# A change to a kernel

A Trainium2 kernel in raw Bass. Each change is traced through the code before it is run; then its result is given, and at the end why.

## The inputs

From the reference program:

~~~python
D_MODEL = 1024
BATCH = 1
SEQ = 1024
DEPTH = 1
DEC_BATCH = 8
DEC_SEQ = 1
PAST_LEN = 256
PAGE_SIZE = 128
HEAD_DIM = 64
DIL_PAIRS = ((128, 1), (512, 4), (2048, 16))
N_DIL = 3
H_G = D_MODEL // 256
N_A_HEADS = N_DIL * H_G
H_B = D_MODEL // 128
A_W = N_A_HEADS * HEAD_DIM
B_W = H_B * HEAD_DIM
N_IN = 3 * A_W + 3 * B_W + 2 * D_MODEL
BLK = 128
Q_BLK = 128
ALIBI_MAX = 8.0
SB_BIAS_INIT = -6.0
N_GROUPS = 4
E_PER = 8
N_EXPERTS = N_GROUPS * E_PER
TOP_K = 2
D_EXPERT = D_MODEL // 2
PLE_DIM = 256
EPS = 1e-6
kernel_name = 'dilated_stickbreak_hmoe_decoder_step'
_drawn_inputs = setup_inputs
def setup_inputs(seed: int = 0) -> dict:
    key = jax.random.key(seed)
    ks = iter(jax.random.split(key, 40))
    nrm = lambda shape, scale: jax.random.normal(next(ks), shape, jnp.float32) * scale
    gain = lambda shape: 1.0 + nrm(shape, 0.02)
    n_pages = PAST_LEN // PAGE_SIZE
    used = DEC_BATCH * n_pages
    n_pool = used + max(1, used // 4)
    page_table = jax.random.permutation(next(ks), n_pool)[:used].reshape(DEC_BATCH, n_pages).astype(jnp.int32)
    return {
        'x_prompt': nrm((BATCH, SEQ, D_MODEL), 1.0),
        'x_sample': nrm((DEC_BATCH, DEC_SEQ, D_MODEL), 1.0),
        'cache_win1': nrm((DEPTH, DEC_BATCH, min(DIL_PAIRS[0][0], PAST_LEN), 2, H_G, HEAD_DIM), 1.0),
        'cache_win2': nrm((DEPTH, DEC_BATCH, min(DIL_PAIRS[1][0], PAST_LEN), 2, H_G, HEAD_DIM), 1.0),
        'cache_win3': nrm((DEPTH, DEC_BATCH, min(DIL_PAIRS[2][0], PAST_LEN), 2, H_G, HEAD_DIM), 1.0),
        'cache_sb': nrm((DEPTH, n_pool, PAGE_SIZE, 2, H_B, HEAD_DIM), 1.0),
        'page_table': page_table,
        'p_prompt': nrm((DEPTH, BATCH, SEQ, PLE_DIM), 1.0),
        'p_sample': nrm((DEPTH, DEC_BATCH, DEC_SEQ, PLE_DIM), 1.0),
        'g_mix': gain((DEPTH, D_MODEL)),
        'w_in': nrm((DEPTH, D_MODEL, N_IN), D_MODEL ** -0.5),
        'w_oa': nrm((DEPTH, H_G * HEAD_DIM, D_MODEL), (H_G * HEAD_DIM) ** -0.5),
        'w_ob': nrm((DEPTH, B_W, D_MODEL), B_W ** -0.5),
        'b_sb': SB_BIAS_INIT + nrm((DEPTH, H_B), 0.5),
        'w_out': nrm((DEPTH, D_MODEL, D_MODEL), D_MODEL ** -0.5),
        'g_moe': gain((DEPTH, D_MODEL)),
        'w_rg': nrm((DEPTH, D_MODEL, N_GROUPS), D_MODEL ** -0.5),
        'b_rg': nrm((DEPTH, N_GROUPS), 0.01),
        'w_re': nrm((DEPTH, D_MODEL, N_GROUPS * E_PER), D_MODEL ** -0.5),
        'b_re': nrm((DEPTH, N_GROUPS * E_PER), 0.01),
        'w_up': nrm((DEPTH, N_EXPERTS, D_MODEL, D_EXPERT), D_MODEL ** -0.5),
        'w_gate': nrm((DEPTH, N_EXPERTS, D_MODEL, D_EXPERT), D_MODEL ** -0.5),
        'w_down': nrm((DEPTH, N_EXPERTS, D_EXPERT, D_MODEL), D_EXPERT ** -0.5),
        'g_ple': gain((DEPTH, D_MODEL)),
        'w_pg': nrm((DEPTH, D_MODEL, D_MODEL), D_MODEL ** -0.5),
        'w_pp': nrm((DEPTH, PLE_DIM, D_MODEL), PLE_DIM ** -0.5),
        'g_final': gain((D_MODEL,)),
    }
def setup_inputs(seed=0):
    import zlib
    import numpy as np
    out = dict(_drawn_inputs(seed))
    spreads = {}
    factors = {'g_mix': 2.838,
     'b_sb': 2.972,
     'b_rg': 24.183,
     'b_re': 13.815,
     'g_ple': 59.159,
     'g_final': 7.838,
     'cache_sb': 8.0,
     'g_moe': 3.97}
    for name, (base, spread) in spreads.items():
        noise = np.random.default_rng([zlib.crc32(name.encode()), seed]).standard_normal(out[name].shape)
        drawn = base * np.exp(spread * noise) if base else spread * noise
        out[name] = __import__('jax').numpy.asarray(drawn.astype(out[name].dtype))
    for name, factor in factors.items():
        out[name] = (out[name] * factor).astype(out[name].dtype)
    return out
~~~

## The kernel

This version passes the check below. Parts that the changes do not touch are left out, as marked.

~~~python
from contextlib import ExitStack
import concourse.bass as bass
from concourse import mybir
F32 = mybir.dt.float32
F32R = mybir.dt.float32r
I32 = mybir.dt.int32
ALU = mybir.AluOpType
ACT = mybir.ActivationFunctionType
AX = mybir.AxisListType.X
P = 128
D = 1024
KD = D // P
SEQ = 1024
DEC = 8
NT = SEQ + DEC
QT = SEQ // P
TT = QT + 1
HD = 64
N_DIL, H_G, H_B = 3, 4, 8
DIL = ((128, 1), (512, 4), (2048, 16))
A_W = N_DIL * H_G * HD
B_W = H_B * HD
QKV = 3 * A_W + 3 * B_W
N_IN = QKV + 2 * D
CHUNKS = QKV // P
CA, CB = A_W // P, B_W // P
# ... lines 27 to 41 left out
NB = MAXBLK + MAXBLK % 2
# ... lines 43 to 47 left out
SLOPES = [2.0 ** (-8.0 * (h + 1) / (N_DIL * H_G)) for h in range(N_DIL * H_G)]
def need(eng, sem, value):
    if not isinstance(value, int) or value > 0:
        eng.wait_ge(sem, value)
# ... lines 52 to 69 left out
class Ahead:
    def __init__(self, g, hold, sem):
        flat2 = g["u2"][:, :, :].rearrange("p t d -> p (t d)")
        u = g["u"][:, :, :].rearrange("p k n -> p (k n)")
        GW = H_G * HD
        HALF = 2 * DEC * GW
# ... lines 76 to 78 left out
        self.kq = hold("c_kq", [P, DEC, self.PG, B_W])
        flat = self.kq[:, :, :, :].rearrange("p b x n -> p (b x n)")
        by_token = lambda t: t.rearrange("p (x b n) -> p x b n", x=2, b=DEC)
# ... lines 82 to 87 stand in the diff
        self.ek_in = [sem(f"e_k_in{b}") for b in range(DEC)]
        self.gw_in = [sem(f"g_w_in{j}") for j in range(2)]
        self.pages = g["cache_sb"].rearrange("a n k c h d -> (a n) k c (h d)")
        self.tok = g["ztok"][SEQ:NT, :]
# ... lines 92 to 110 left out
def norm_and_project(nc, g, x_of):
    ctx = ExitStack()
    with ctx:
# ... lines 114 to 121 stand in the diff
        zd = flat2[0:DEC, TT * D - 2 * P:TT * D].rearrange("p (b n) -> p b n", b=2)
        turn_ps = [ctx.enter_context(nc.psum_tensor(f"p_turn{j}", [P, KD, P], F32)) for j in range(2)]
# ... lines 124 to 131 left out
        acc_full, zc_full, tail_full, tail_read, tp_full, zk_full, wh_full, wl_full, uh_full, ul_full = map(sem, (
# ... lines 133 to 146 left out
        uh, ul, ident, zT, ztok = g["uh"], g["ul"], g["ident"], g["zT"], g["ztok"]
        win_v = g["w_in"].rearrange("a (k p) n -> p (a k) n", p=P)
        zt_v = ztok[0:SEQ, :].rearrange("(t p) n -> p t n", p=P)
        block = ctx.enter_context(nc.Block())
        PASSES = CHUNKS // 2
        QUERIES = (CA + CB) // 2
        KEPT = PASSES - QUERIES
# ... lines 154 to 169 left out
        def final(it):
            return isinstance(it, int) and it == PASSES - 1
# ... lines 172 to 174 left out
        def _(sp):
# ... lines 176 to 190 left out
            def ahead(n):
# ... lines 192 to 205 left out
                if n == 3:
# ... lines 207 to 210 left out
                    for x in range(N_DIL):
                        a.query(sp, x, a.kq_in)
                        a.own_row(sp, a.Q, 0, x, a.kq_in)
# ... lines 214 to 219 stand in the diff
                pe.wait_ge(zc_full, it * 2 * NSPLIT + (b + 1) * NSPLIT)
                for n, (t0, m) in enumerate(GROUPS if kept else ()):
                    need(pe, zk_full, it * 4 + (2 * b + n - 1 - 4 * QUERIES))
# ... lines 223 to 225 left out
                need(pe, tail_read, it * 2 + (b - 1))
                if not (final(it) and b == 1):
                    pe.wait_ge(zc_full, it * 2 * NSPLIT + (b + 1) * NSPLIT + 1)
                pe.transpose(tail[b], zc[:, b, SEQ:NT], ident[:, :]).then_inc(tail_full, 1)
            def chunk_part(b, s, ks):
                t = slice(s * NS, (s + 1) * NS)
                for k in ks:
                    last = products(pe, acc[b * NSPLIT + s][:, 0:NS], wh[:, b, k, :], wl[:, b, k, :],
# ... lines 234 to 243 left out
            def first_chunks():
# ... lines 245 to 248 left out
                for n, (s, b, h) in enumerate(parts):
# ... lines 250 to 252 left out
                    if h == 0:
                        pe.wait_ge(wl_full, b + 1)
# ... lines 255 to 259 left out
            def step(it, shift, kept):
# ... lines 261 to 264 left out
                for b in range(2):
                    need(pe, zc_full, (it - 1) * 2 * NSPLIT + (b + 1) * NSPLIT)
                    need(pe, tail_read, it * 2 + (b - 2))
                    pe.wait_ge(wl_full, it * 2 + (b + 1))
# ... lines 269 to 277 left out
        def _(act):
            def cut(it, b):
                act.wait_ge(w_in[b], it * 16 + 16)
                if isinstance(it, int) and it == 1:
                    act.wait_ge(acc_full, 2 * NSPLIT - 1 + b)
                else:
                    need(act, acc_full, (it - 1) * 2 * NSPLIT + (b + 1) * NSPLIT)
                act.activation(wh[:, b, :, :], w[:, b, :, :], ACT.Copy).then_inc(wh_full, 1)
# ... lines 286 to 299 left out
            for t in range(TT):
# ... lines 301 to 305 left out
                act.activation(uh[:, :, t * P:t * P + r], turn_ps[t % 2][:, :, 0:r], ACT.Copy).then_inc(uh_full, 1)
                if t in (1, 2):
                    cut(0, t - 1)
            def step(it, shift, kept):
                for b in range(2):
                    need(act, tail_full, it * 2 + (b - 1))
                    need(act, z_out[b], it * 16)
                    for s in range(NSPLIT):
# ... lines 314 to 316 left out
                            act.wait_ge(acc_full, it * 2 * NSPLIT + (b * NSPLIT + s + 1))
                        act.activation(zc[:, b, s * NS:(s + 1) * NS], acc[b * NSPLIT + s][:, 0:NS],
# ... lines 319 to 324 stand in the diff
                                  zc[:, b, :]).then_inc(z_out[b], 16)
            each_pass(act, step)
            for b in range(2):
                act.wait_ge(z_out[b], PASSES * 16)
        @block.vector
        def _(dve):
            def cut(it, b):
                dve.wait_ge(wh_full, it * 2 + (b + 1))
                dve.tensor_tensor(wl[:, b, :, :], w[:, b, :, :], wh[:, b, :, :], ALU.subtract).then_inc(wl_full, 1)
# ... lines 334 to 349 left out
            def low(t):
                r, at = rows(t), slice(t * P, t * P + rows(t))
                dve.wait_ge(uh_full, t + 1)
                dve.tensor_tensor(ul[:, :, at], turn_ps[t % 2][:, :, 0:r], uh[:, :, at], ALU.subtract).then_inc(ul_full, 1)
# ... lines 354 to 357 left out
            for t in range(TT + 1):
# ... lines 359 to 369 left out
                if t in (2, 3):
                    cut(0, t - 2)
            def step(it, shift, kept):
# ... lines 373 to 378 stand in the diff
                        need(dve, k_out[b], it * 16)
                    for n, (t0, m) in enumerate(GROUPS if kept else ()):
                        dve.wait_ge(tp_full, it * 4 + (2 * b + n + 1 - 4 * QUERIES))
                        dve.tensor_copy(zk[:, b, t0:t0 + m, :], tp[n][:, :, :]).then_inc(zk_full, 1)
                    dve.wait_ge(tail_full, it * 2 + (b + 1))
                    dve.tensor_copy(zd[:, b, :], tail[b]).then_inc(tail_read, 1)
            each_pass(dve, step)
        @block.gpsimd
        def _(pool):
# ... lines 388 to 390 left out
                               base=0, pattern=[[-1, P]], channel_multiplier=1).then_inc(g["ident_set"], 1)
# ... lines 392 to 398 stand in the diff
                        pool.dma_start(zt_v[:, :, at], zk[:, b, :, :]).then_inc(k_out[b], 16)
                    pool.wait_ge(tail_read, it * 2 + (b + 1))
                    pool.dma_start(ztok[SEQ:NT, at], zd[:, b, :]).then_inc(k_out[b], 16)
# ... lines 402 to 406 left out
        p_, x = (it, j - lag) if j >= lag else (it - 1, j - lag + size)
# ... lines 408 to 419 left out
def window_rows(g):
    ztok = g["ztok"]
    GW = H_G * HD
# ... lines 423 to 431 left out
def stick_and_gates(nc, g, c0):
    ctx = ExitStack()
    with ctx:
        sb = lambda n, s, d=F32: ctx.enter_context(nc.sbuf_tensor(n, s, d))
        sem = lambda n: ctx.enter_context(nc.semaphore(n))
# ... lines 437 to 441 left out
        AB, KB, HALF = 7, 4, 512
# ... lines 443 to 446 left out
        CHUNK = M * NSPLIT
# ... lines 448 to 450 left out
        bias = (g["opening"]["bias"], sb("s_bias", [P, 2]))
# ... lines 452 to 457 left out
        gw = g["opening"]["gw"]
        gwh = sb("s_g_wh", [P, 2, KD, P], F32R)
        gwl = sb("s_g_wl", [P, 2, KD, P], F32R)
        gate = g["spare"]
        S = ps("s_S", [P, 2, HALF])
# ... lines 463 to 471 left out
        gw_in = g["opening"]["gw_in"]
        g_out = g["stick_out"]
        gwh_full, gwl_full, acc_full, gate_full = map(sem, ("s_wh_full", "s_wl_full", "s_acc_full", "s_gate_full"))
        ident, zT, ztok, obT, uh, ul, gT = (g[n] for n in ("ident", "zT", "ztok", "obT", "uh", "ul", "gT"))
# ... lines 476 to 508 left out
        ahead = CHUNK
# ... lines 510 to 518 left out
        def _(sp):
# ... lines 520 to 526 left out
            def load_gate(c):
                need(sp, gwl_full, c)
                sp.dma_start(gw[:, :, :], win_v[:, :, QKV + (c0 + c) * P:QKV + (c0 + c + 1) * P]).then_inc(gw_in, 16)
# ... lines 530 to 546 left out
        def _(pe):
# ... lines 548 to 579 left out
            def gates(m0, m1):
                for m in range(m0, m1):
# ... lines 582 to 587 left out
                    kk, part = divmod(x, 3)
# ... lines 589 to 606 left out
        def _(act):
            def cut(c):
                act.wait_ge(gw_in, 16 * (c + 1))
                need(act, acc_full, (c - 1) * NSPLIT)
                act.activation(gwh[:, c % 2, :, :], gw[:, :, :], ACT.Copy).then_inc(gwh_full, 1)
# ... lines 612 to 621 left out
            for s in range(LAST + 1):
# ... lines 623 to 630 left out
                if s < U and piece(s // 2, s % 2) > 0:
                    st, c = divmod(s, 2)
                    p_, n = st // QT, piece(st, c)
                    cols = slice(c * HALF, c * HALF + n)
                    if st % QT == 0 and c == 0:
                        act.wait_ge(minus_full, p_ + 1)
                    for b in range(2):
# ... lines 638 to 641 left out
                        act.activation(keep[:, u % KB, cols], S[:, b, 0:n], ACT.Sigmoid, scale=-SCALE,
                                       bias=minus[:, p_ % 2, b:b + 1]).then_inc(sig_full, 1)
                        if c == 0 and u >= AB:
                            act.wait_ge(tp_full, first[u - AB] + count[u - AB])
                        act.activation(take[:, u % AB, cols], S[:, b, 0:n], ACT.Sigmoid, scale=SCALE,
                                       bias=bias[p_ % 2][:, b:b + 1]).then_inc(sig_full, 1)
# ... lines 648 to 670 left out
        def _(dve):
            def cut(c):
                dve.wait_ge(gwh_full, c + 1)
                dve.tensor_tensor(gwl[:, c % 2, :, :], gw[:, :, :], gwh[:, c % 2, :, :],
                                  ALU.subtract).then_inc(gwl_full, 1)
# ... lines 676 to 679 left out
            for s in range(LAST + 1):
# ... lines 681 to 694 left out
                if live(s, TURN):
# ... lines 696 to 699 left out
                    dve.tensor_tensor(aT[:, u % 2, t0 * P:(t0 + m) * P], tp[(first[u] + count[u] - 1) % 2][:, 0:m * P],
                                      seen[:, HALF - m * P:HALF], ALU.mult).then_inc(edge_read, 1)
# ... lines 702 to 707 left out
def dilated(nc, g):
    ctx = ExitStack()
    with ctx:
        sb = lambda n, s, d=F32: ctx.enter_context(nc.sbuf_tensor("d_" + n, s, d))
        sem = lambda n: ctx.enter_context(nc.semaphore("d_" + n))
# ... lines 713 to 715 left out
        UNITS = 2 * QT
        TOTAL = PAIRS * UNITS
        HALF = SEQ // 2
        BAND = 2 * P
# ... lines 720 to 742 left out
        START = [sum(width(y) for y in range(u)) for u in range(UNITS + 1)]
# ... lines 744 to 768 left out
        v = sb("v", [P, N_DIL, QT, P])
        boh = sb("boh", [P, CB, NT], F32R)
        bol = sb("bol", [P, CB, NT], F32R)
        woh = sb("woh", [P, 2, CB, P], F32R)
        wol = sb("wol", [P, 2, CB, P], F32R)
        wo = g["m_w"]
        kept_y = g["spare"]
        row = sb("row", [P, 2, START[UNITS]])
        pT = sb("pT", [P, 2, 2, 512])
        bias = sb("bias", [P, H_G, N_DIL, BAND])
        acc = sb("acc", [P, PAIRS, SEQ])
        inv = sb("inv", [P, PAIRS, SEQ])
# ... lines 781 to 784 left out
        total = sb("total", [P, PAIRS, 2, QT])
        mrows = sb("mrows", [ROWS, PAIRS, 2, P])
        drows = sb("drows", [ROWS, PAIRS, 2, P])
        dist = row[:, 0, 0:BAND].bitcast(I32)
        rest = row[:, 0, BAND:2 * BAND].bitcast(I32)
        off = row[:, 1, 0:N_DIL * BAND].rearrange("p (x n) -> p x n", x=N_DIL)
        md = row[:, 1, N_DIL * BAND:2 * N_DIL * BAND].rearrange("p (x n) -> p x n", x=N_DIL)
        S = [[ps(f"S{n}{b}", [P, 512]) for b in range(2)] for n in range(2)]
        tp = [ps(f"tp{b}", [P, 512]) for b in range(2)]
        O = ps("O", [P, 512])
        yacc = ps("yacc", [P, 512])
        nat_ps = O[0:ROWS, P:2 * P]
# ... lines 797 to 799 left out
        drawn, kept, bias_step, bias_set = map(sem, ("drawn", "kept", "bias_step", "bias_set"))
# ... lines 801 to 804 left out
            "nat_full", "nat_kept", "far_full", "sum_full", "total_step", "inv_full", "inv_kept"))
        pT_full = [sem(f"pT_full{b}") for b in range(2)]
# ... lines 807 to 812 stand in the diff
        m_in = [[sem(f"m_in{p_}{n}") for n in range(2)] for p_ in range(PAIRS)]
        n_out = [[sem(f"n_out{p_}{n}") for n in range(2)] for p_ in range(PAIRS)]
        n_in = [[sem(f"n_in{p_}{n}") for n in range(2)] for p_ in range(PAIRS)]
        ident, zT, ztok, oaT, obT, ybT = g["ident"], g["zT"], g["ztok"], g["oaT"], g["obT"], g["ybT"]
# ... lines 817 to 825 left out
        def load_qk(eng, p_, x):
            c = x * PAIRS + p_
            eng.dma_start(q[:, x, :], zT[c, :, 0:SEQ]).then_inc(qk_in[p_][x], 16)
            eng.dma_start(k[:, x, :], zT[CA + c, :, 0:SEQ]).then_inc(qk_in[p_][x], 16)
        def load_v(eng, p_, xs):
            for x in xs:
                c = 2 * A_W + (x * PAIRS + p_) * P
                if x == 0:
                    eng.dma_start(v[:, x, :, :], ztok[0:SEQ, c:c + P].rearrange("(t p) n -> p t n", p=P))\
                        .then_inc(v_in[p_], 16)
                else:
                    for h in range(2):
                        eng.dma_start(v[:, x, h * STRIDE:(h + 1) * STRIDE, :],
                                      ztok[h * HALF:(h + 1) * HALF, c:c + P]
                                      .rearrange("(n r) c -> n r c", r=STRIDE)).then_inc(v_in[p_], 16)
        @block.sync
        def _(sp):
# ... lines 843 to 848 left out
            def classes_out(p_, src, at, dst, out_sem, in_sem):
                for b in range(2):
# ... lines 851 to 857 stand in the diff
                    natural_out(p_)
# ... lines 859 to 864 left out
                    sp.wait_ge(row_full, 2 * (p_ + 1) * UNITS)
# ... lines 866 to 869 left out
                    else:
                        sp.wait_ge(o_full, UNITS)
                        load_v(sp, 1, [1, 2])
                for p_ in range(PAIRS):
                    sp.wait_ge(p_full, 2 * (p_ + 1) * UNITS)
# ... lines 875 to 878 left out
                    for b in range(2):
                        sp.dma_start(inv[b * HD:(b + 1) * HD, p_, :],
                                     maxes[p_, 3, b, :].unsqueeze(0).broadcast_to([HD, SEQ])).then_inc(n_in[p_][1], 16)
        @block.gpsimd
        def _(pool):
            clear(pool, g["past_sems"])
            pool.iota(dist[:, :], pattern=[[-1, BAND]], base=P, channel_multiplier=1).then_inc(drawn, 1)
            pool.wait_ge(bias_step, 3)
            for x in range(N_DIL):
                pool.affine_select(out=md[:, x, :], in_=md[:, x, :], compare_op=ALU.is_ge, fill=NEG, base=P,
                                   pattern=[[-1, BAND]], channel_multiplier=1).then_inc(kept, 1)
            for x in range(2):
                pool.wait_ge(kept, x + 1)
                pool.affine_select(out=md[:, x, :], in_=md[:, x, :], compare_op=ALU.is_ge, fill=NEG,
                                   base=REACH[x] - P, pattern=[[1, BAND]], channel_multiplier=-1).then_inc(kept, 1)
# ... lines 894 to 905 stand in the diff
            def scores(a):
                p_, u = place(a)
# ... lines 908 to 914 stand in the diff
                        last = pe.matmul(S[a % 2][b][:, c:c + m * P], q[h, x, queries(u)], k[h, x, keys(u, x, m)],
# ... lines 916 to 919 left out
            def turn(a):
                p_, u = place(a)
                for b in range(2):
                    pe.wait_ge(p_full, 2 * a + b + 1)
                    need(pe, pT_full[b], a)
                    for t in range(width(u) // P):
                        c = START[u] + t * P
                        last = pe.transpose(tp[b][:, t * P:(t + 1) * P], row[:, b, c:c + P], ident[:, :])
# ... lines 928 to 962 left out
            def natural_rows(p_):
                pe.wait_ge(row_full, 2 * (p_ * UNITS + QT))
# ... lines 965 to 974 left out
            def other_part(s):
                for m in range(first_m[s], first_m[s] + plan[s]):
                    piece, x = divmod(m, M)
                    c, t = piece // NSPLIT, slice(piece % NSPLIT * NS, (piece % NSPLIT + 1) * NS)
                    kk, n = divmod(x, 3)
# ... lines 980 to 982 left out
                    if piece == 0 and n == 0:
                        pe.wait_ge(bol_full, kk + 1)
# ... lines 985 to 1010 left out
        def _(act):
# ... lines 1012 to 1014 left out
            def weight_high(c):
                act.wait_ge(wo_in[c % 2], 16 * (c // 2 + 1))
                need(act, yacc_full, (c - 1) * NSPLIT)
                act.activation(woh[:, c % 2, :, :], wo[:, c % 2, :, :], ACT.Copy).then_inc(woh_full, 1)
            def keep(piece):
# ... lines 1020 to 1022 left out
                act.activation(kept_y[:, c % 2, n * NS:(n + 1) * NS], yacc[:, 0:NS], ACT.Copy).then_inc(y_full, 1)
                if n == 0 and 1 <= c and c + 3 < KD:
                    load_weight(c + 3)
                if n == NSPLIT - 1:
                    if c + 2 < KD:
# ... lines 1028 to 1039 stand in the diff
                load_weight(c)
            for c in range(2):
                act.wait_ge(g["stick_out"][c], 16 * ((2 * KD - DECODE_GATES + 1 - c) // 2))
            for s in range(LAST):
                if s in evict_at:
                    keep(evict_at[s])
                if s in at_evict and place(at_evict[s])[1] < QT:
# ... lines 1047 to 1049 left out
                    act.activation(acc[:, p_, queries(u)], O[:, 0:P], ACT.Copy).then_inc(oa_read, 1)
                if s in at_turn:
# ... lines 1052 to 1055 left out
                    act.activation(pT[:, a % 2, 1, 0:n], tp[1][:, 0:n], ACT.Copy).then_inc(pT_full[1], 1)
                if s in at_exp:
# ... lines 1058 to 1060 left out
                    for b in range(2):
                        r = row[:, b, START[u]:START[u + 1]]
                        act.activation(r, r, ACT.Exp, scale=SCALE, bias=one(nm, p_, b, u),
# ... lines 1064 to 1067 left out
        def _(dve):
            dve.wait_ge(drawn, 1)
            for x in range(N_DIL):
                if x < 2:
                    dve.tensor_scalar(md[:, x, :], dist[:, :], -8.0 * DIL[x][1], None, ALU.mult).then_inc(bias_step, 1)
                else:
                    dve.tensor_scalar(rest[:, :], dist[:, :], OTHER - 1, None, ALU.bitwise_and).then_inc(bias_set, 1)
                    dve.wait_ge(bias_set, 1)
                    dve.tensor_scalar(off[:, x, :], rest[:, :], 0.0, NEG, ALU.is_gt, ALU.mult).then_inc(bias_set, 1)
                    dve.wait_ge(bias_set, 2)
# ... lines 1078 to 1089 stand in the diff
                    dve.wait_ge(row_full, 2 * (p_ + 1) * UNITS)
                    dve.tensor_tensor(oth[:, p_, 1, :, :], oth[:, p_, 1, :, :], mst[:, p_, 1, :, :],
# ... lines 1092 to 1109 left out
                if s in at_score:
                    a = at_score[s]
                    p_, u = place(a)
                    for b in range(2):
                        dve.wait_ge(s_full, 2 * a + b + 1)
                        if p_:
                            dve.wait_ge(tp_full, 2 * (a - UNITS) + b + 1)
# ... lines 1117 to 1141 left out
                if s in at_done:
# ... lines 1143 to 1145 left out
                    dve.tensor_tensor(oaT[:, p_, 0:SEQ], acc[:, p_, :], inv[:, p_, :], ALU.mult).then_inc(fin, 1)
def decode_and_gates(nc, g, chunks):
    ctx = ExitStack()
    with ctx:
        sb = lambda n, s, d=F32: ctx.enter_context(nc.sbuf_tensor(n, s, d))
        sem = lambda n: ctx.enter_context(nc.semaphore(n))
        ps = lambda n, s: ctx.enter_context(nc.psum_tensor(n, s, F32))
        GW = H_G * HD
        BHD, BHS = DEC * H_G, DEC * H_B
# ... lines 1155 to 1157 left out
        M = KD * 3
        GROUPS = chunks * NSPLIT
# ... lines 1160 to 1166 stand in the diff
        a = g["ahead"]
        K, Q, V, PK, PV, gw = a.K, a.Q, a.V, a.PK, a.kq, a.gw
        BANK = 512
        d_mask = flat2[:, CB * NT:CB * NT + BANK]
        d_own = flat2[:, CB * NT + BANK:CB * NT + 2 * BANK]
        s_own = [flat2[:, 0:BANK], flat2[:, BANK:2 * BANK]]
# ... lines 1173 to 1180 stand in the diff
        dist = small[:, 256:259]
        sl = small[:, 260:260 + 2 * H_G].rearrange("p (x h) -> p x h", x=2)
        bias = small[:, 268:268 + 2 * H_G].rearrange("p (x h) -> p x h", x=2)
# ... lines 1184 to 1201 left out
        pool_step, bias_set, dve_step, scored, s_full, sT_full, row_full, p_full, pn_full, \
            pT_full, pT_read, oT_full, done, d_masks, s_masks, o_full, d_own_full, s_own_full = map(sem, (
# ... lines 1204 to 1211 left out
        kq_in, v_in, ek_in, gw_in = a.kq_in, a.v_in, a.ek_in, a.gw_in
        g_out = g["decode_out"]
        gwh_full, gwl_full, acc_full, gate_full = map(sem, ("g_wh_full", "g_wl_full", "g_acc_full", "g_gate_full"))
        ident, ztok, oaT, obT, uh, ul, gT = (g[n] for n in ("ident", "ztok", "oaT", "obT", "uh", "ul", "gT"))
# ... lines 1216 to 1218 left out
        def _(sp):
            for x in range(N_DIL):
                a.own_row(sp, K, A_W, x, kq_in)
            for x in range(N_DIL):
# ... lines 1223 to 1225 left out
                a.load_page(sp, PV, b, 1, ev_in)
            o = g["opening"]
# ... lines 1228 to 1233 stand in the diff
            sp.dma_start(o["gw"][:, :, :], win_v[:, :, QKV + chunks * P:QKV + (chunks + 1) * P]).then_inc(o["gw_in"], 16)
            sp.dma_start(o["v"][:, :, :], ztok[0:SEQ, :].rearrange("(t p) n -> p t n", p=P)
                         [:, :, 3 * A_W + 2 * B_W:3 * A_W + 2 * B_W + P]).then_inc(o["qkv_in"][0], 16)
        @block.gpsimd
        def _(pool):
# ... lines 1239 to 1284 left out
            pool.memset(mx[:, :], 0.0).then_inc(bias_set, 1)
# ... lines 1286 to 1294 left out
        def _(dve):
            steps = [0]
            def then(ins):
                steps[0] += 1
# ... lines 1299 to 1305 stand in the diff
                if x == 0:
                    dve.wait_ge(kq_in, 12 * 16)
# ... lines 1308 to 1311 left out
                if x == 0:
                    dve.wait_ge(bias_set, 1)
                sv = s[:, x, :].rearrange("p (b h) -> p b h", h=H_G)
                dve.scalar_tensor_tensor(out=sv, in0=sv, scalar=SCALE,
                                         in1=bias[:, x, :].unsqueeze(1).to_broadcast([P, DEC, H_G]),
                                         op0=ALU.mult, op1=ALU.subtract).then_inc(s_full, 1)
# ... lines 1318 to 1334 left out
            def outputs(dst, src, full):
                dve.wait_ge(full, 1)
                dve.tensor_copy(dst, src).then_inc(done, 1)
# ... lines 1338 to 1347 left out
            def stick_chain():
                dve.wait_ge(z_full, 1)
                dve.tensor_scalar(ew.bitcast(I32), z.bitcast(I32), 0x7FFFFFFF, None, ALU.bitwise_and)\
                    .then_inc(w_full, 1)
                then(dve.tensor_scalar(er, z, 0.0, None, ALU.max))
# ... lines 1353 to 1359 stand in the diff
                if n == 0:
                    dilated_scores(0)
# ... lines 1362 to 1369 left out
                if n == D_VALUES + 2:
                    outputs(oaT[:, :, SEQ:NT], oT_ps, oT_full)
# ... lines 1372 to 1380 left out
                if n == S_VALUES + 2:
                    outputs(obT[:, :, SEQ:NT], eoT_ps, eoT_full)
        @block.scalar
        def _(act):
            def load_gate(c):
                act.dma_start(gw[c % 2], win_v[:, :, QKV + c * P:QKV + (c + 1) * P]).then_inc(gw_in[c % 2], 16)
            def cut(c):
                act.wait_ge(gw_in[c % 2], 16 * (c // 2 + 1))
# ... lines 1389 to 1401 stand in the diff
                act.activation(gate[:, c % 2, x * NS:(x + 1) * NS], acc[grp % 3][:, 0:NS], ACT.Copy).then_inc(gate_full, 1)
# ... lines 1403 to 1409 stand in the diff
            for b in range(DEC):
                act.dma_start(e_bias[b * H_B:(b + 1) * H_B, :], g["b_sb"].rearrange("a (h x) -> (a h) x", x=1))\
                    .then_inc(ebias_in, 16)
            for n in range(STEPS):
                if n in cut_at:
                    cut(cut_at[n])
                if n == D_SCORES_T:
                    act.wait_ge(row_full, 1)
                    act.activation(st[:, :, :], st[:, :, :], ACT.Exp, bias=mx[:, 1:2], accum_out=mx[:, 2:3])\
                        .then_inc(p_full, 1)
                if n == S_SCORES_T:
                    act.wait_ge(esT_full, 1)
                    act.wait_ge(ebias_in, 16 * DEC)
                    act.activation(z, es_ps.rearrange("p a b -> p (a b)"), ACT.Identity, scale=SCALE,
                                   bias=e_bias[:, :]).then_inc(z_full, 1)
# ... lines 1425 to 1427 left out
                    act.activation(ew, ew, ACT.Ln, bias=1.0).then_inc(t_full, 1)
# ... lines 1429 to 1433 left out
        def _(pe):
# ... lines 1435 to 1441 stand in the diff
                                    ul[:, kk, t], kk == 0, kk == KD - 1)
                    if kk == KD - 1:
                        last.then_inc(acc_full, 1)
                    if between and kk in (KD // 4 - 1, KD - 1):
                        between(kk // 4)
# ... lines 1447 to 1512 left out
def merge_and_residual(nc, g, x_of, p_all, p_last):
    ctx = ExitStack()
    with ctx:
        sb = lambda n, s, d=F32: ctx.enter_context(nc.sbuf_tensor(n, s, d))
        sem = lambda n: ctx.enter_context(nc.semaphore(n))
# ... lines 1518 to 1534 left out
        wh, wl = (sb(n, [P, KD, D], F32R) for n in ("r_wh", "r_wl"))
# ... lines 1536 to 1576 left out
        wh_full, wl_full, small_in, acc_full, h_full, ssq, mean, root, inv, u2_full, tp_full, u2T_full, lg_full, lg_read, cleared = \
# ... lines 1578 to 1646 left out
        def _(pe):
            def group(j):
# ... lines 1649 to 1653 left out
                for i in range(q):
                    cols = slice((c + i) * P, (c + i + 1) * P)
# ... lines 1656 to 1689 left out
            for t in range(TT):
# ... lines 1691 to 1693 left out
                for k in range(KD):
# ... lines 1695 to 1698 left out
                    for c in range(2):
                        cols = slice(c * 512, (c + 1) * 512)
# ... lines 1701 to 1925 left out
def route(nc, g):
    ctx = ExitStack()
    with ctx:
        sb = lambda n, s, d=F32: ctx.enter_context(nc.sbuf_tensor("t_" + n, s, d))
        sem = lambda n: ctx.enter_context(nc.semaphore("t_" + n))
# ... lines 1931 to 1949 left out
        inv, second, token, pad, row = (sb(n, [P, NB]) for n in ("inv", "second", "token", "pad", "row"))
# ... lines 1951 to 2021 left out
        def _(pe):
            def product(t):
# ... lines 2024 to 2026 left out
                for c in range(2):
                    cols = slice(c * 512, (c + 1) * 512)
# ... lines 2029 to 2145 left out
def experts_and_finish(nc, g, y_of):
    ctx = ExitStack()
    with ctx:
        sb = lambda n, s, d=F32: ctx.enter_context(nc.sbuf_tensor("x_" + n, s, d))
        sem = lambda n: ctx.enter_context(nc.semaphore("x_" + n))
# ... lines 2151 to 2181 left out
        C = D // 2
# ... lines 2183 to 2229 left out
        def _(sp):
# ... lines 2231 to 2248 left out
            def last_rows(np_):
# ... lines 2250 to 2299 left out
        def _(pe):
# ... lines 2301 to 2328 left out
            def down(n, b, it):
                pe.wait_ge(hl_full, n + 1)
                need(pe, y_read, n * 2)
                for k in range(KF):
                    pe.wait_ge(dl_full, n * KF + (k + 1))
                    for c in range(2):
                        cols = slice(c * 512, (c + 1) * 512)
# ... lines 2336 to 2366 left out
            def decode_half(c):
                cols = slice(c * C, (c + 1) * C)
# ... lines 2369 to 2377 left out
            def gated_half(v, c):
                r = rows(at(v))
                cols = slice(c * C, (c + 1) * C)
# ... lines 2381 to 2521 left out
        def _(dve):
# ... lines 2523 to 2615 left out
            def last_gated(v):
# ... lines 2617 to 2619 left out
                for c in range(2):
                    cols = slice(c * C, (c + 1) * C)
# ... lines 2622 to 2705 left out
def build(nc, g):
    ctx = ExitStack()
    with ctx:
        def dram(n, s, d=F32):
            return nc.dram_tensor(n, s, d, kind="Internal").ap()
        def sb(n, s, d=F32):
            return ctx.enter_context(nc.sbuf_tensor(n, s, d))
        weights = ExitStack()
        def held(n, s, d=F32):
            return weights.enter_context(nc.sbuf_tensor(n, s, d))
        g = dict(g)
        g["zT"] = dram("zT", (CHUNKS, P, NT))
        g["ztok"] = dram("ztok", (NT, QKV))
        g["gT"] = nc.dram_tensor("gT", (2 * KD, P, NT), F32, kind="Internal").ap()
# ... lines 2720 to 2724 left out
        g["maxes"] = dram("maxes", (H_G // 2, 4, 2, SEQ))
        g["meta"] = nc.dram_tensor("meta", (P, 4), I32, kind="Internal").ap()
        g["ident"] = sb("ident", [P, P])
# ... lines 2728 to 2733 stand in the diff
            g[n] = [ctx.enter_context(nc.semaphore(f"{n}{j}")) for j in range(2)]
        g["kept"] = ctx.enter_context(nc.semaphore("kept"))
# ... lines 2736 to 2745 left out
        uh = nc.sbuf_tensor("uh", [P, KD, NT], F32R, side="right")
        g["uh"] = uh.__enter__()
        ul = nc.sbuf_tensor("ul", [P, KD, NT], F32R, side="right")
        g["ul"] = ul.__enter__()
        with nc.sbuf_tensor("u2", [P, TT, D], F32) as u2:
# ... lines 2751 to 2757 left out
            ahead_sem = lambda n: ctx.enter_context(nc.semaphore(n))
            with nc.sbuf_tensor("s_bias0", [P, 2], F32) as bias0, nc.sbuf_tensor("u", [P, KD, NT], F32) as g["u"]:
                g["ahead"] = Ahead(g, lambda n, s, d=F32: opened.enter_context(nc.sbuf_tensor(n, s, d)), ahead_sem)
# ... lines 2761 to 2766 left out
                                "gw": by_tile(part[3], KD), "q1": part[4], "k1": part[5], "v1": by_tile(part[6], QT), "r0": part[7], **opening}
# ... lines 2768 to 2777 left out
            g["t_const_set"] = ctx.enter_context(nc.semaphore("t_const"))
# ... lines 2779 to 2797 left out
            g["x_x_in"], g["pp_out"], g["x_y_out"] = ([ctx.enter_context(nc.semaphore(f"{n}{b}")) for b in range(2)] for n in ("x_x_in", "pp_out", "x_y_out"))
            for n in ("wg_in", "wu_in"):
                g["x_" + n] = [ctx.enter_context(nc.semaphore(f"x_{n}{j}")) for j in range(2)]
            for n in ("gh_full", "uh_full", "gl_full", "ul_full", "x_clear", "idx_full", "gather_due"):
                g["x_" + n] = ctx.enter_context(nc.semaphore("x_" + n))
# ... lines 2803 to 2827 left out
    for n, shape in _OUT:
# ... lines 2829 to 2833 left out
~~~

## The check

Each version is built for the chip and then run in the instruction-level simulator with its race detector on. The run must end, and the outputs must be finite and agree with the reference within bounds. A version can fail by a data race, a semaphore race, a deadlock, NaN or inf, wrong values, a read of memory that it has not written, or a refusal by the build. The simulator fills memory that was never written with NaN and refuses most reads of bytes that still belong to an earlier tile.

## Change 1, to the kernel above

~~~diff
--- before.py
+++ after.py
@@ -82,6 +82,7 @@
         self.K, self.Q, self.V = by_token(flat[:, 0:HALF]), by_token(flat[:, HALF:2 * HALF]), by_token(flat2[:, 0:HALF])
         self.PK = u[:, 0:DEC * self.PG * B_W].rearrange("p (b x n) -> p b x n", b=DEC, x=self.PG)
         self.table = hold("e_table", [1, DEC * self.PG], I32)
+        self.wh, self.wl = (hold(n, [P, 2, KD, P], F32R) for n in ("p_wh", "p_wl"))
         self.gw = [hold("g_w", [P, KD, P])[:, :, :],
                    flat2[:, (CB + 1) * NT:(CB + 1) * NT + KD * P].rearrange("p (k n) -> p k n", k=KD)]
         self.kq_in, self.v_in, self.table_in = sem("c_kq_in"), sem("c_v_in"), sem("e_table_in")
@@ -114,8 +115,7 @@
         sb = lambda n, s, d=F32: ctx.enter_context(nc.sbuf_tensor(n, s, d))
         sem = lambda n: ctx.enter_context(nc.semaphore(n))
         w = sb("p_w", [P, 2, KD, P])
-        wh = sb("p_wh", [P, 2, KD, P], F32R)
-        wl = sb("p_wl", [P, 2, KD, P], F32R)
+        wh, wl = g["ahead"].wh, g["ahead"].wl
         zc = sb("p_zc", [P, 2, NT])
         flat2 = g["u2"][:, :, :].rearrange("p t d -> p (t d)")
         zk = flat2[:, (CB + 2) * NT:(CB + 2) * NT + 2 * QT * P].rearrange("p (b t n) -> p b t n", b=2, t=QT)
@@ -214,6 +214,12 @@
             each_pass(sp, step, ahead)
             for c in range(2):
                 sp.dma_start(a.gw[c], win_v[:, :, QKV + c * P:QKV + (c + 1) * P]).then_inc(a.gw_in[c], 16)
+            for b in range(2):
+                cols = slice((CHUNKS - 2 + b) * P, (CHUNKS - 1 + b) * P)
+                sp.wait_ge(zk_full, 4 * (KEPT - 1) + 2 * (b + 1))
+                sp.dma_start(zt_v[:, :, cols], zk[:, b, :, :]).then_inc(g["last_rows"], 16)
+                sp.wait_ge(tail_read, 2 * (PASSES - 1) + b + 1)
+                sp.dma_start(ztok[SEQ:NT, cols], zd[:, b, :]).then_inc(g["last_rows"], 16)
         @block.tensor
         def _(pe):
             def turn(it, b, kept):
@@ -319,6 +325,9 @@
                                        ACT.Copy).then_inc(zc_full, 1)
                     if not final(it):
                         cut(it + 1, b)
+                    elif b == 0:
+                        act.wait_ge(a.gw_in[0], 16)
+                        act.activation(wh[:, 0, :, :], a.gw[0], ACT.Copy).then_inc(wh_full, 1)
                 for b in range(2):
                     act.wait_ge(zc_full, it * 2 * NSPLIT + (b + 1) * NSPLIT)
                     act.dma_start(zT[bass.ds(it * 2 + (b + shift), 1), :, :].rearrange("a p n -> (a p) n"),
@@ -373,6 +382,9 @@
                 for b in range(2):
                     if not final(it):
                         cut(it + 1, b)
+                    elif b == 0:
+                        dve.wait_ge(wh_full, 2 * PASSES + 1)
+                        dve.tensor_tensor(wl[:, 0, :, :], a.gw[0], wh[:, 0, :, :], ALU.subtract).then_inc(wl_full, 1)
                     if kept:
                         dve.wait_ge(k_out[b], it * 32 - QUERIES * 16)
                     else:
@@ -392,7 +404,7 @@
             for t in (a.K, a.Q, a.V):
                 pool.memset(t[:, 1, :, :], 0.0).then_inc(cleared, 1)
             def step(it, shift, kept):
-                for b in range(2):
+                for b in () if final(it) else range(2):
                     at = bass.ds((it * 2 + (b + shift)) * P, P)
                     if kept:
                         pool.wait_ge(zk_full, it * 4 + (2 * (b + 1) - 4 * QUERIES))
@@ -807,6 +819,7 @@
         wo_in, y_out = ([sem(f"{n}{b}") for b in range(2)] for n in ("wo_in", "y_out"))
         boh_full, bol_full, woh_full, wol_full, yacc_full, y_full = map(sem, (
             "boh_full", "bol_full", "woh_full", "wol_full", "yacc_full", "y_full"))
+        first_in = sem("first_in")
         qk_in = [[sem(f"qk_in{p_}{x}") for x in range(N_DIL)] for p_ in range(PAIRS)]
         v_in = [sem(f"v_in{p_}") for p_ in range(PAIRS)]
         m_out = [[sem(f"m_out{p_}{n}") for n in range(2)] for p_ in range(PAIRS)]
@@ -851,7 +864,10 @@
                     sp.dma_start(classes(p_, at)[:, b, :, :], by_class(src, p_)[:, b, :, :]).then_inc(out_sem, 16)
                 sp.wait_ge(out_sem, 32)
                 sp.dma_start(dst, natural(p_, at)).then_inc(in_sem, 16)
-            for x in range(N_DIL):
+            for cols, done in ((slice(0, HALF), first_in), (slice(HALF, SEQ), qk_in[0][0])):
+                sp.dma_start(q[:, 0, cols], zT[0, :, cols]).then_inc(done, 16)
+                sp.dma_start(k[:, 0, cols], zT[CA, :, cols]).then_inc(done, 16)
+            for x in range(1, N_DIL):
                 load_qk(sp, 0, x)
             with nc.allow_non_contiguous_dma(reason="maxima and sums in another order"):
                 for p_ in range(PAIRS):
@@ -894,12 +910,10 @@
             def weight_low(c):
                 pool.wait_ge(woh_full, c + 1)
                 pool.tensor_tensor(wol[:, c % 2, :, :], wo[:, c % 2, :, :], woh[:, c % 2, :, :], ALU.subtract).then_inc(wol_full, 1)
-            for c in range(2):
-                weight_low(c)
             for kk in range(CB):
                 pool.wait_ge(boh_full, kk + 1)
                 pool.tensor_tensor(bol[:, kk, :], obT[:, kk, :], boh[:, kk, :], ALU.subtract).then_inc(bol_full, 1)
-            for c in range(2, KD):
+            for c in range(KD):
                 weight_low(c)
         @block.tensor
         def _(pe):
@@ -908,7 +922,9 @@
                 need(pe, row_full, 2 * (a - 1))
                 c = 0
                 for x, m in parts(u):
-                    if u in (0, QT):
+                    if a == 0:
+                        pe.wait_ge(first_in, 32)
+                    elif u in (QT // 2 if p_ == 0 else 0, QT):
                         pe.wait_ge(qk_in[p_][x], 32)
                     for b in range(2):
                         h = slice(b * HD, (b + 1) * HD)
@@ -1028,12 +1044,13 @@
                         weight_high(c + 2)
                     act.wait_ge(y_full, piece + 1)
                     act.dma_start(ybT[c, :, :], kept_y[:, c % 2, :]).then_inc(y_out[c % 2], 16)
+            for kk in range(CB):
+                act.activation(boh[:, kk, :], obT[:, kk, :], ACT.Copy).then_inc(boh_full, 1)
+            act.wait_ge(qk_in[0][0], 32)
             for c in range(2):
                 load_weight(c)
             act.wait_ge(qk_in[0][1], 32)
             load_v(act, 0, range(N_DIL))
-            for kk in range(CB):
-                act.activation(boh[:, kk, :], obT[:, kk, :], ACT.Copy).then_inc(boh_full, 1)
             for c in range(2):
                 weight_high(c)
             for c in range(2, 4):
@@ -1078,12 +1095,20 @@
                     dve.scalar_tensor_tensor(out=md[:, x, :], in0=dist[:, :], scalar=-8.0 * STRIDE, in1=off[:, x, :],
                                              op0=ALU.mult, op1=ALU.add).then_inc(bias_step, 1)
             dve.wait_ge(kept, 5)
-            for h in range(H_G):
-                for x in range(N_DIL):
-                    dve.tensor_scalar(bias[:, h, x, :], md[:, x, :], SLOPES[x * H_G + h], None, ALU.mult)\
-                        .then_inc(bias_set, 1)
-            dve.wait_ge(bias_set, 2 + H_G * N_DIL)
+            def sloped(heads, sets):
+                for h in heads:
+                    for x in sets:
+                        dve.tensor_scalar(bias[:, h, x, :], md[:, x, :], SLOPES[x * H_G + h], None, ALU.mult)\
+                            .then_inc(bias_set, 1)
+            sloped((0, 1), (0,))
+            dve.wait_ge(bias_set, 2 + 2)
             for s in range(LAST):
+                if s == 2:
+                    sloped((0, 1), (1, 2))
+                if s == 4:
+                    sloped((2, 3), range(N_DIL))
+                if s == QT:
+                    dve.wait_ge(bias_set, 2 + H_G * N_DIL)
                 if s in at_joint:
                     p_ = at_joint[s]
                     dve.wait_ge(m_in[p_][0], 32)
@@ -1160,7 +1185,7 @@
         D_SCORES_T, D_PROBS_T, D_VALUES = 4, 5, 6
         S_SCORES_T, S_WEIGHTS_T, S_VALUES = 10, 11, 13
         STEPS = GROUPS + 2
-        ROWS_OUT = 16 * (2 * (CHUNKS // 2) - (CA + CB) // 2)
+        ROWS_OUT = 16 * (2 * (CHUNKS // 2 - 1) - (CA + CB) // 2)
         S_SCORES = {4: (0, 2), 5: (2, 4), 6: (4, 6), 7: (6, 8)}
         cut_at = {max(0, (c - 1) * NSPLIT): c for c in range(1, chunks)}
         flat2 = g["u2"][:, :, :].rearrange("p t d -> p (t d)")
@@ -1173,8 +1198,7 @@
         s_mask = flat2[:, NT + DEC:NT + DEC + BANK]
         wide = sb("e_wide", [P, DEC, B_W])
         Qs = wide
-        gwh = sb("g_wh", [P, 2, KD, P], F32R)
-        gwl = sb("g_wl", [P, 2, KD, P], F32R)
+        gwh, gwl = a.wh, a.wl
         gate = g["spare"]
         small = g["spare_small"]
         st = small[0:BHD, 0:2 * P].rearrange("p (x n) -> p x n", x=2)
@@ -1228,6 +1252,7 @@
             sp.wait_ge(es_full, DEC * PG)
             for b in range(2):
                 sp.wait_ge(g["pool_dma"][b], ROWS_OUT)
+            sp.wait_ge(g["last_rows"], 64)
             sp.dma_start(o["q"][:, :], g["zT"][3 * CA, :, 0:SEQ]).then_inc(o["qkv_in"][0], 16)
             sp.dma_start(o["k"][:, :], g["zT"][3 * CA + CB, :, 0:SEQ]).then_inc(o["qkv_in"][0], 16)
             sp.dma_start(o["bias"][:, :], g["b_sb"][:, 0:2].broadcast_to([P, 2])).then_inc(o["qkv_in"][0], 16)
@@ -1299,7 +1324,7 @@
                 ins.then_inc(dve_step, 1)
                 dve.wait_ge(dve_step, steps[0])
             def cut(c):
-                dve.wait_ge(gwh_full, c + 1)
+                dve.wait_ge(gwh_full, c)
                 dve.tensor_tensor(gwl[:, c % 2, :, :], gw[c % 2], gwh[:, c % 2, :, :],
                                   ALU.subtract).then_inc(gwl_full, 1)
             def dilated_scores(x):
@@ -1353,7 +1378,6 @@
                 dve.wait_ge(t_full, 2)
                 then(dve.tensor_tensor_scan(cum[:, ::-1], ew[:, ::-1], er[:, ::-1], 0.0, ALU.add, ALU.add))
                 dve.tensor_tensor(z, z, cum, ALU.subtract).then_inc(al_full, 1)
-            cut(0)
             for n in range(STEPS):
                 if n in cut_at:
                     cut(cut_at[n])
@@ -1389,13 +1413,14 @@
                 need(act, acc_full, (c - 1) * NSPLIT)
                 act.activation(gwh[:, c % 2, :, :], gw[c % 2], ACT.Copy).then_inc(gwh_full, 1)
                 if c + 2 < chunks:
-                    act.wait_ge(gwl_full, c + 1)
+                    act.wait_ge(gwl_full, c)
                     load_gate(c + 2)
             def evict(grp):
                 c, x = divmod(grp, NSPLIT)
                 if grp == 0:
                     for b in range(2):
                         act.wait_ge(g["pool_dma"][b], ROWS_OUT)
+                    act.wait_ge(g["last_rows"], 64)
                 if x == 0:
                     need(act, g_out[c % 2], 16 * (c // 2))
                 act.wait_ge(acc_full, grp + 1)
@@ -1403,7 +1428,7 @@
                 if x == NSPLIT - 1:
                     act.wait_ge(gate_full, grp + 1)
                     act.dma_start(gT[c, :, :], gate[:, c % 2, :]).then_inc(g_out[c % 2], 16)
-            cut(0)
+            load_gate(2)
             act.dma_start(Qs[:, :, :], ztok[SEQ:NT, 3 * A_W:3 * A_W + B_W].unsqueeze(0)
                           .broadcast_to([P, DEC, B_W])).then_inc(eq_in, 16)
             act.preload_act_table_set("natural_log_exp_and_others")
@@ -1435,7 +1460,7 @@
             def gates(grp, between):
                 c, x = divmod(grp, NSPLIT)
                 t = slice(x * NS, (x + 1) * NS)
-                pe.wait_ge(gwl_full, c + 1)
+                need(pe, gwl_full, c)
                 need(pe, gate_full, grp - 2)
                 for kk in range(KD):
                     last = products(pe, acc[grp % 3][:, 0:NS], gwh[:, c % 2, kk, :], gwl[:, c % 2, kk, :], uh[:, kk, t],
@@ -2728,6 +2753,7 @@
         g["ident_set"] = ctx.enter_context(nc.semaphore("ident_set"))
         g["pool_dma"] = [ctx.enter_context(nc.semaphore("pool_dma_" + n)) for n in (
             "ztok_out0", "ztok_out1", "rows_moved", "y_out0", "y_out1", "y_in0", "y_in1")]
+        g["last_rows"] = ctx.enter_context(nc.semaphore("ztok_last"))
         opening = {"qkv_in": [ctx.enter_context(nc.semaphore(f"s_qkv_in{j}")) for j in range(2)],
                    "gw_in": ctx.enter_context(nc.semaphore("s_g_w_in"))}
         for n in ("decode_out", "stick_out"):
~~~

### Trace

1. Hunks in order.
- `Ahead` now holds `p_wh`/`p_wl`; the norm phase and the decode phase alias them in place of their own pairs.
- SP writes the last two chunks' rows to `ztok`, incrementing `last_rows`.
- ACT and DVE cut gate chunk 0 in the last pass, into slot 0.
- Pool skips the final pass, and `ROWS_OUT` drops.
- In `dilated`, q/k set 0 arrives in two halves with a new `first_in`. Pool does `bol` before `wol`, PE waits differ, and ACT is reordered.
- DVE spreads its bias products over steps 2 and 4.
- In decode, the `gwh_full`/`gwl_full` counts move down by one. `cut(0)` is gone, `load_gate(2)` is added, and `last_rows` is waited.

2. Space. Each F32R tile is 2·8·128·4 = 8192 bytes. The norm phase had two and has two. Decode had `g_wh` and `g_wl` and now shares the held pair. Neither phase's sum grows. Where `opened` closes is left out.

3. Do the moved rows keep their columns and counts? CHUNKS = 3840/128 = 30, PASSES = 15, QUERIES = 5, KEPT = 10. SP waits `zk_full` at 4·9+2(b+1) = 38 and 40. Pool's old expression at it = 14 gives 56+2(b+1)-20, the same. `tail_read` is 29 and 30. Columns are chunks 28 and 29, the final pass if its shift is 0; the shifts are not printed. Each `k_out[b]` formerly ended at 5·16+10·32 = 400 and now ends at 368; 16·(28-5) = 368. DVE's last `k_out` wait is 14·32-80 = 368, so it is met by passes up to 13.

4. Who reads the last rows? They are B's values. The printed SP load of `o["v"]` is preceded by `sp.wait_ge(g["last_rows"], 64)`, four DMAs of 16. `evict` waits 64 too. Decode's own-token value load is in left-out lines and cannot be judged.

5. Norm phase, early cut. ACT in the final pass with b = 0 has waited `acc_full` through the last split of chunk 0, so PE has finished with `wh[:, 0]` and `wl[:, 0]`. ACT waits `a.gw_in[0]` 16, which SP's load supplies. `wh_full` counts 30 cuts plus one; `2 * PASSES + 1` = 31. Can this lock? PE's tail turn for b = 0 wants ACT's first eviction of b = 1, behind the gw wait. SP issues gw before its new `zk_full` waits, so the printed waits make no cycle.
   `gw[1]` spans 5160 to 6184, below `zk` at 6192, so the SP loads and the outgoing rows do not overlap.

6. Decode counts. `load_gate(2)` refills `gw[0]`, raising `gw_in[0]` to 32. Its readers ran in the previous Block. ACT `cut(1)` raises `gwh_full` to 1, DVE `cut(1)` waits 1 and raises `gwl_full` to 1, and ACT then waits 1 before `load_gate(3)`. Gates 0 need nothing; gates 1 wait 1. `cut(2)` waits `gw_in[0]` 32 and `acc_full` NSPLIT, which frees slot 0. The middle trips repeat this. The last two skip the load by `if c + 2 < chunks`. The counts agree.

7. q/k halves. `first_in` collects 32 from two DMAs, and `qk_in[0][0]` still collects 32. Unit 0 waits `first_in`. Units 1 to 3 read queries and preceding keys below column 512, already landed. Unit 4 = `QT // 2` waits `qk_in[0][0]`, and unit 8 waits sets 1 and 2. For pair 1 the test is `u in (0, QT)` as before. This assumes units under QT use set 0 only, which the bias order also assumes.

8. ACT and Pool reorder. `boh` is produced before any wait. Pool takes every `boh_full` and then does `weight_low(0)` onward. ACT's `weight_high` for 0 and 1 follows `boh`, so Pool's later waits are supplied. Pool waits on nothing that ACT produces only after a Pool result that is still behind it.

9. DVE bias products. Their source is `md = row[:, 1, N_DIL * BAND:2 * N_DIL * BAND]`, which is `row[:, 1, 768:1536]`: set 0 at 768:1024, set 1 at 1024:1280, set 2 at 1280:1536. The same `row` takes the scores at `START[u]:START[u + 1]`. The old code made all twelve products and waited `2 + H_G * N_DIL` before the loop, so `md` was dead by then. Is it still dead now?

10. Run the offsets. Unit 0 has one key block and is 128 wide; later natural units have two and are 256 wide. START = 0, 128, 384, 640, 896, 1152. Unit 2 ends at 640 and unit 3 covers 640:896. At s == 2, `sloped((0, 1), (1, 2))` reads 1024:1536, untouched under a lag of zero (units 0 and 1 end at 384). At s == 4, `sloped((2, 3), range(N_DIL))` reads 768:1536. With unit a scored in step a, unit 3 has by then written head 1's 640:896, so columns 768:896 of set 0 are scores.

11. Is the lag zero? `at_score` is built in left-out lines. The new `if s == QT` wait stands exactly where unit 8 first needs sets 1 and 2 if unit = step, which points to zero. With a lag of one, unit 3 would be scored after the s == 4 products and the read would be clean. The printed text does not close this.

12. What would the failure look like? `bias[:, 2:4, 0, 0:128]` would be a slope times finite scores instead of distances and NEG. Pair 1's natural units would add these, so masking and ALiBi would be wrong. A race is also possible: the read of unit 3's bytes follows on the same engine, and the Trainium skill's VectorE page says the DRAIN does not make such a read safe. PE takes the per-row results at `row_full`; whether DVE waits on the score write inside a unit is left out. With such a wait the clobber is ordered and only the values are wrong.

13. Bias results themselves. Step 0 needs heads 0 and 1 of set 0, covered by `bias_set` 4. The rest are waited at s == QT, count 14 = 2+4+8: 2 for `rest`/`off`, 2 first, 4 and 6 more. These reads are ordered.

14. Weighing. The semaphore counts and the early gate cut hold. The riskiest access is the s == 4 read of `md` from bytes the scores reuse. Under the likely step numbering, finite wrong biases for heads 2 and 3 are forecast, with a reported race second. A one-step lag would leave that read clean.

Verdict before the run: it gives wrong values (chance of passing: 45 in 100).

### Result

The version failed with a data race.

~~~text
RaceCondition: Single-core race (core 0)
READ(d_row) without proper synchronization with prior op WRITE(d_row) which is DVE instruction #421, but this READ is only synchronized with DVE instructions through #410.
Prior Instruction I-8952 : DVE TENSOR_TENSOR_REDUCE_ADD_MAX wait:S[d_s_full]>=8 out=[dt.float32@d_row_set+5632:[[9984, 128], [1, 256]], dt.float32@d_mst_set+11:[[64, 128], [1, 1]]] in=[dt.float32@d_bias_set+768:[[3072, 128], [1, 256]], dt.float32@d_S11_set:[[512, 128], [1, 256]], -1000000000000000000000000000000, 1] isa_opcode=174 verify=True op_name=TENSOR_TENSOR_REDUCE_ADD_MAX rd1_en=True subdim=0 shape=CustomDveShape.TTSS imm2=0.0 row=1 perf_max=0 stateful=False 
Current Instruction I-8953 : DVE TensorScalarPtr out=[dt.float32@d_bias_set+1536:[[3072, 128], [1, 256]]] in=[dt.float32@d_row_set+5760:[[9984, 128], [1, 256]], 0.25] op0=AluOpType.mult reverse0=False op1=AluOpType.bypass reverse1=False apply_transpose=False is_tensor_scalar_addr=False is_scalar_tensor_tensor=False is_tensor_tensor_scan=False negate_second_output=False  update:S[d_bias_set]++1
~~~

## Trying a fix

Step 10's overlap: `READ(d_row)` begins at 5760 = 4992+768, inside the write at 5632 = 4992+640, 256 wide. Wait `S[d_s_full]>=8` marks unit 3, head 1, closing step 11's lag. Heads 2 and 3 need their products, completed, before unit 3.

~~~diff
--- before.py
+++ after.py
@@ -1106,7 +1106,6 @@
                 if s == 2:
                     sloped((0, 1), (1, 2))
-                if s == 4:
+                if s == 3:
                     sloped((2, 3), range(N_DIL))
-                if s == QT:
                     dve.wait_ge(bias_set, 2 + H_G * N_DIL)
                 if s in at_joint:
~~~

At the head of step 3 head 1's scores end at 640, below `md` at 768. The count is 2+2+4+6 = 14, all from DVE instructions already issued, so the moved wait cannot lock. It finishes every read of `md` before unit 3 overwrites it, and still precedes unit 8's use of sets 1 and 2. The remaining risk is a later fault in the reordered weight or gate work, which the first race may have hidden. Chance of passing: 86 in 100.

The patched version passed the check.

The run confirms the cause; the patched version was not run on a chip. The patch cures the fault: unit 3 now comes after the reads of `md`. The moved wait also covers the products of step 2 before unit 4 reaches their columns. It gives up the products' spread to step 4 and holds DVE at step 3 for all fourteen counts; no run tested the earlier step without that wait.

## Why change 1 failed

A DVE read of bytes that an earlier DVE instruction wrote needs a wait that covers that write, or an explicit drain. The rule comes from the message and from the Trainium skill's VectorE page. Before the change, all twelve products and their wait preceded the loop.

A chip would be harmed as well: the code overwrites the distances before they are read, so even ordered execution gives wrong biases to head 2 and, by the same read, head 3.

The trace in hindsight. The cause was reached in steps 9 to 12; the wrong part is the ranking in steps 12 and 14. Step 12 called a race merely "also possible" and left open whether a wait on the score write inside the unit orders the clobber. Step 14 then put wrong values first and "a reported race second".

The printed new lines show no `wait_ge` between `if s == 4` and `sloped((2, 3), range(N_DIL))`. The checker meets the unordered pair before any output is compared, and the cited VectorE rule already covered it. Whether an earlier unprinted wait covered the write was unseen, but the new lines supplied none.

Step 11 left the lag open, though the `if s == QT` wait pointed to zero. The columns of step 10 recount correctly, and the patched version has neither the read of clobbered columns nor the race.

To carry over. When setup work is moved into a loop whose outputs share its scratch buffer, compute which columns each iteration has already written before the moved read. If they overlap and no wait or explicit drain orders the read after the write, even on one engine, forecast a race before wrong values.
